# A change to a kernel

A Trainium2 kernel in raw Bass. Each change is traced through the code before it is run; then its result is given, and at the end why.

## The inputs

From the reference program:

~~~python
D_MODEL = 2048
BATCH = 1
SEQ = 256
DEPTH = 1
CHUNK = 64
Q_BLOCK = 2 * CHUNK
MIX_WIDTH = D_MODEL
ATTN_WIDTH = MIX_WIDTH // 2
ATTN_HEADS = 8
ATTN_HEAD_DIM = ATTN_WIDTH // ATTN_HEADS
LRU_WIDTH = MIX_WIDTH - ATTN_WIDTH
LRU_BLOCKS = 8
LRU_BLOCK_DIM = LRU_WIDTH // LRU_BLOCKS
CONV_WIDTH = 4
LRU_C = 8.0
OFF_Q = 0
OFF_K = OFF_Q + ATTN_WIDTH
OFF_V = OFF_K + ATTN_WIDTH
OFF_F = OFF_V + ATTN_WIDTH
OFF_LX = OFF_F + ATTN_HEADS
OFF_LY = OFF_LX + LRU_WIDTH
IN_COLS = OFF_LY + LRU_WIDTH
PEER_HEADS = 8
PEER_N_KEYS = 128
PEER_N_EXPERTS = PEER_N_KEYS * PEER_N_KEYS
PEER_QUERY_DIM = 256
PEER_HALF = PEER_QUERY_DIM // 2
PEER_TOPK = 16
PEER_TOKEN_BLOCK = 128
N_ADA = 6
EPS = 1e-6
DEPTH_2 = 2
N_A = DEPTH_2 // 2
N_B = DEPTH_2 - N_A
SSM_WIDTH = D_MODEL
SSM_GROUP = 16
SSM_GROUPS = SSM_WIDTH // SSM_GROUP
SSM_STATE = 64
N_HEADS = 16
N_KV = 4
HPG = N_HEADS // N_KV
HEAD_DIM = D_MODEL // N_HEADS
ATT_WIDTH = N_HEADS * HEAD_DIM
N_BRANCH = 3
CMP_LEN = 32
CMP_STRIDE = 16
def setup_inputs(seed=0):
    out = dict(first_inputs(seed))
    for name, value in second_inputs(seed + 1).items():
        if name != "x":
            out[name + "_2"] = value
    return out
def setup_inputs(seed=0):
    import zlib
    import numpy as np
    out = dict(_drawn_inputs(seed))
    spreads = {}
    factors = {'conv_b': 3.9,
     'lru_b_a': 8.0,
     'lru_b_x': 8.0,
     'g_attn_out': 2.811,
     'norm_g_2': 8.0,
     'mod_b_2': 8.0,
     'ssm_lam_re_2': 8.0,
     'ssm_b_re_2': 2.834,
     'ssm_b_im_2': 2.784,
     'ssm_c_re_2': 2.868,
     'ssm_c_im_2': 2.815,
     'ssm_b_glu_2': 8.0,
     'kv_norm_g_2': 8.0,
     'kv_mod_b_2': 8.0,
     'cmp_pe_2': 23.472,
     'cmp_b1_2': 39.889,
     'cmp_b2_2': 64.0,
     'final_norm_g_2': 8.179}
    for name, (base, spread) in spreads.items():
        noise = np.random.default_rng([zlib.crc32(name.encode()), seed]).standard_normal(out[name].shape)
        drawn = base * np.exp(spread * noise) if base else spread * noise
        out[name] = __import__('jax').numpy.asarray(drawn.astype(out[name].dtype))
    for name, factor in factors.items():
        out[name] = (out[name] * factor).astype(out[name].dtype)
    return out
~~~

## The kernel

This version passes the check below. Parts that the changes do not touch are left out, as marked.

~~~python
import concourse.bass as bass
from concourse import mybir
from contextlib import ExitStack
import numpy as np
F32 = mybir.dt.float32
F32R = mybir.dt.float32r
BF16 = mybir.dt.bfloat16
U32 = mybir.dt.uint32
I32 = mybir.dt.int32
ALU = mybir.AluOpType
ACT = mybir.ActivationFunctionType
AX = mybir.AxisListType.X
P = 128
T = 256
D = 2048
KT = D // P
R = 4
# ... lines 18 to 27 left out
KV = 4
HPG = 4
NCMP = (T - 32) // 16 + 1
CMP_L = 32
PAIRS = 64
# ... lines 33 to 35 left out
STAGES = dict(shift_scale=(4, 8, 0, 2), heads=(8, HEADS, 5, 3), w_out=(20, 2, 8, 12), topk=(8, 4, 4, 0),
              peer=(24, 16, 16, 8), ssm=(4, 8, 4, 0), glu=(8, 2, 8, 0), ssm_out=(8, 2, 8, 0), kv=(8, 3, 8, 0),
              nsa=(16, KV, 16, 0), w_o=(8, 2, 8, 0))
# ... lines 39 to 44 left out
DVE_K = 5
# ... lines 46 to 57 left out
def build(nc, a, debug=None):
    ctx = ExitStack()
    with ctx:
        def sb(name, shape, dt=F32):
            return ctx.enter_context(nc.sbuf_tensor(name, shape, dt))
        def sem(name):
            return ctx.enter_context(nc.semaphore(name))
        ring = sb("ring", [P, R, KT, P])
        x = sb("x", [P, KT, T])
        Hhi = sb("Hhi", [P, KT, T], F32R)
        Hlo = sb("Hlo", [P, KT, T], F32R)
        Ghi = sb("Ghi", [P, 8, T], F32R)
        Glo = sb("Glo", [P, 8, T], F32R)
# ... lines 71 to 77 stand in the diff
        ident = sb("ident", [P, P])
        ones = sb("ones", [P, T])
        iota_t = sb("iota_t", [P, T])
        cmp_neg = sb("cmp_neg", [P, 2, NCMP])
        cmp_one = sb("cmp_one", [P, 2, NCMP])
        in16 = sb("in16", [P, 8])
        par16 = sb("par16", [P, 2])
        in64 = sb("in64", [P, 2])
        neg64 = sb("neg64", [P, 2])
        ident16 = sb("ident16", [P, P], BF16)
# ... lines 88 to 94 left out
        banks = [ctx.enter_context(nc.psum_tensor(f"bank{i}", [P, 512], F32)) for i in range(4)]
        WA = ctx.enter_context(nc.psum_tensor("work_a", [P, 512], F32))
        WB = ctx.enter_context(nc.psum_tensor("work_b", [P, 512], F32))
        WC = ctx.enter_context(nc.psum_tensor("work_c", [P, 512], F32))
        def V(name, n=None):
            o = VOFF[name]
            return vec[:, o:o + (n or dict(VEC)[name])]
# ... lines 102 to 127 left out
        rowmax, rowsum, rowrec = r(2), r(2), r(2)
        sp8, lam_t = r(2, 8), r(3, 8)
        fl = r(6, T, parts=8)
        cm = r(2, T, parts=8)
# ... lines 132 to 138 stand in the diff
        r.at = 7 * T // 2
        weight = var[:, 0]
        eqB = var[:, 0, 0:P].bitcast(BF16).rearrange("p (b c) -> p b c", c=QW)
        Wd = r(2, QW, T)
# ... lines 143 to 164 left out
        Y = r(KT, T)
        SZ = r(KT, T)
        BB = r(2, KT, 64)
        theta = r(PAIRS + 4)
        mag = r(PAIRS)
# ... lines 170 to 172 left out
        Bst = r(2, 2, 2, 64)
        Cst = r(2, 2, 4, 2, 16)
        Us = r(2, T)
        tab = cond[:].rearrange("p (a b c d) -> p a b c d", a=2, b=2, c=2)
        ph, rn, Wr = sd, rstd, var
        P1, P2 = r(2, T), r(2, T)
        Z = r(2, 2, T)
        Q1, Q2 = r(2, T), r(2, T)
        X = r(2, 2, T)
# ... lines 182 to 218 left out
        slot_loaded = [sem(f"slot{i}_loaded") for i in range(R)]
        slot_free = [sem(f"slot{i}_free") for i in range(R)]
        bank_free = [sem(f"bank{i}_free") for i in range(4)]
# ... lines 222 to 225 left out
        def s(name):
            if name not in S:
                S[name] = sem(name)
            return S[name]
# ... lines 230 to 256 left out
        def loaded(eng, stage, i, pos):
            eng.wait_ge(slot_loaded[pos % R], 16 * (use_of(stage, i, pos) + 1))
        def product(eng, stage, i, gemm):
            eng.wait_ge(half_done, half_of(stage, i, gemm, 1) + 3)
        def half_chunk(pos, half, by_column=False):
            if by_column:
                return ring[:, pos % R].rearrange("p k n -> p (k n)")\
                    .rearrange("p (k n) -> p k n", k=8)[:, :, P * half:P * half + P]
            return ring[:, pos % R, 8 * half:8 * half + 8, :]
        @block.sync
        def _(sp):
            def load(stage, i, pos, src, first=False):
                if not first:
                    sp.wait_ge(slot_free[pos % R], 2 * use_of(stage, i, pos))
                sp.dma_start(ring[:, pos % R], src).then_inc(slot_loaded[pos % R], 16)
# ... lines 272 to 315 left out
            plain("nsa", a["w_qz"])
# ... lines 317 to 319 left out
            sp.wait_ge(s("stored"), 16)
        @block.tensor
        def _(pe):
# ... lines 323 to 332 stand in the diff
                        kk = 8 * half + k
                        mm(out, whi[:, half, k, :], rhs[0][:, kk, :], start=(kk == 0), stop=False)
                        mm(out, whi[:, half, k, :], rhs[1][:, kk, :], start=False, stop=False)
                    pe.wait_ge(s("lo_dve"), n + 1)
                    pe.wait_ge(s("lo_pool"), n + 1)
                    for k in range(8):
                        kk = 8 * half + k
                        last = mm(out, wlo[:, half, k, :], rhs[0][:, kk, :], start=False, stop=(kk == KT - 1))
                    last.then_inc(half_done, 1)
            def gemm_v(g, n_, bank, need):
                pe.wait_ge(bank_free[bank], need + 1)
                for dd in range(2):
# ... lines 345 to 352 left out
                    pe.wait_ge(s("lo_dve"), n + 1)
                    pe.wait_ge(s("lo_pool"), n + 1)
# ... lines 355 to 386 left out
            with pe.Fori(0, HEADS) as i:
# ... lines 388 to 422 left out
                mm(WA[:, P:T], Vr[:, 1, :], PT[:, 2, :], start=False, stop=True).then_inc(s("attn_in_psum"), 1)
# ... lines 424 to 473 left out
            with pe.Fori(0, 16) as g:
                for n in range(8):
                    gemm("peer", g, n, banks[n % 4][:, 0:T], n % 4, uses[n % 4] + 4 * g + n // 4)
                    if n % 4 == 2:
                        spread_unit(4 * g + 16 + n // 4, (WB, WC)[n // 4])
                for n in range(8):
                    gemm_v(g, n, n % 4, uses[n % 4] + 4 * g + 2 + n // 4)
                    if n % 4 == 2:
                        spread_unit(4 * g + 18 + n // 4, (WB, WC)[n // 4])
            for b in range(4):
                uses[b] += 64
            meet(pe, met)
            norm_sums("final")
            norm_sums("l0")
# ... lines 488 to 522 stand in the diff
            plain("glu")
            split_done("glu")
            plain("ssm_out")
# ... lines 526 to 556 left out
            for g in range(KV):
                last = nc.tensor.transpose(WA[0:NCMP, P * g:P * g + P], VCt[:, g, :], ident[:])
            last.then_inc(s("vc_in_psum"), 1)
            split_done("l1")
            for tt in range(2):
                for k in range(KT):
                    last = mm(WB[:, 64 * tt:64 * tt + 48], SQ[:, k, P * tt:P * tt + P], wg[:, k, :],
                              start=(k == 0), stop=(k == KT - 1))
            last.then_inc(s("gt_in_psum"), 1)
            meet(pe, met)
# ... lines 567 to 577 stand in the diff
                        for qt in range(2):
                            nk = P * (qt + 1)
                            out = (WA, WB)[br][:, P * qt:P * qt + nk]
                            mm(out, Qg[:, hh, P * qt:P * qt + P], KVT[:, (2 + 2 * br) * KV + g, 0:nk],
                               start=True, stop=False)
                            last = mm(out[:, P * qt:P * qt + P], ident16[:], causal16[:], start=False, stop=True)
                    for qt in range(2):
                        out = WC[:, 16 * qt:16 * qt + NCMP]
# ... lines 586 to 592 stand in the diff
                            nc.tensor.transpose((WA, WB)[br][:, P * b:P * b + P], Pn[:, br, b, :], ident[:])
# ... lines 594 to 600 stand in the diff
                        w = (WA, WB)[br]
                        mm(w[:, 0:P], Vg[:, br, 0, :], PTn[:, br, 0, :], start=True, stop=True)
                        mm(w[:, P:T], Vg[:, br, 0, :], PTn[:, br, 1, :], start=True, stop=False)
                        mm(w[:, P:T], Vg[:, br, 1, :], PTn[:, br, 2, :], start=False, stop=True)
# ... lines 605 to 611 stand in the diff
            split_done("o")
            plain("w_o")
            meet(pe, met)
            norm_sums("final2")
        @block.scalar
# ... lines 617 to 625 stand in the diff
                    if work is not None:
                        work(half)
# ... lines 628 to 634 stand in the diff
                n = NORMS[name]
                act.wait_ge(s("norm_src"), n + 1)
                for j in range(4):
# ... lines 638 to 648 left out
            for b in range(4):
                act.sem_inc(bank_free[b], 1)
            act.dma_start(cond[:], a["c"].broadcast_to([P, D])).then_inc(s("cond_loaded"), 16)
# ... lines 652 to 663 left out
            A(cond[:], cond[:], ACT.Silu).then_inc(s("cond_ready"), 1)
# ... lines 665 to 698 left out
            with act.Fori(0, HEADS) as i:
# ... lines 700 to 703 left out
                A(Kh, banks[0][:, T:2 * T], ACT.Copy).then_inc(bank_free[0], 1)
# ... lines 705 to 707 left out
                A(VTh, banks[1][:, 0:T], ACT.Copy).then_inc(bank_free[1], 1)
# ... lines 709 to 712 left out
                A(Pr[:, 1:3, :].rearrange("p a b -> p (a b)"), WA[:, P:3 * P], ACT.Exp, bias=rowmax[:, 1:2],
                  accum_out=rowsum[:, 1:2])
                act.drain().then_inc(s("exps_ready"), 1)
                act.wait_ge(s("vrows_in_psum"), i + 1)
                A(Vr.rearrange("p a b -> p (a b)"), WB[:, 0:T], ACT.Copy).then_inc(s("vrows_ready"), 1)
# ... lines 718 to 725 left out
                A(PT.rearrange("p a b -> p (a b)"), WB[:, 0:3 * P], ACT.Copy).then_inc(s("pt_ready"), 1)
# ... lines 727 to 732 left out
                A(LY, banks[3][:, 0:T], ACT.Gelu_apprx_tanh).then_inc(bank_free[3], 1)
# ... lines 734 to 737 left out
                A(M[:, bass.ds(i, 1), :], WA[:, 0:T], ACT.Copy).then_inc(s("attn_ready"), 1)
# ... lines 739 to 751 left out
            with act.Fori(0, 4) as i:
                for h in range(2):
# ... lines 754 to 757 left out
                    for half in range(2):
                        product(act, "topk", i, 2 * h + half)
                        A(Qp[:, half, :], banks[half][:, 0:T], ACT.Copy).then_inc(bank_free[half], 1)
# ... lines 761 to 770 left out
            act.dma_start(cond[:], a["c2"].broadcast_to([P, D])).then_inc(s("cond_loaded"), 16)
            act.sem_inc(s("wd_copied"), 2)
            act.wait_ge(s("cond_loaded"), 32)
            A(cond[:], cond[:], ACT.Silu).then_inc(s("cond_ready"), 1)
            def copy_unit(unit, bank, buf, tok):
                act.wait_ge(s("hot_used"), 2 * unit + 4)
                A(Wd[:, buf, :, bass.ds(tok, 16)],
                  bank[:].rearrange("p (t i) -> p i t", i=QW), ACT.Copy).then_inc(s("wd_copied"), 1)
# ... lines 779 to 781 left out
            with act.Fori(0, 2) as o:
                for par in range(2):
                    act.wait_ge(s("g_ready"), 64 * o + 32 * par + 1)
                    with act.Fori(0, 4) as q:
                        g = 8 * o + 4 * par + q
                        def hidden(n):
                            product(act, "peer", g, n)
                            act.wait_ge(s("gelu_free"), 8 * g + n + 1)
                            A(GL[:, n % 2, :], banks[n % 4][:, 0:T], ACT.Gelu_apprx_tanh).then_inc(bank_free[n % 4], 1)
                            act.drain().then_inc(s("gelu_ready"), 1)
                        for c in range(16):
                            def work(half):
# ... lines 794 to 814 left out
            def table(duo, col, n, free):
                for k in range(2):
                    A(ph[:, k, :], iota_t[:], ACT.Copy, scale=theta[:, bass.ds(col + k, 1)])
                act.drain()
                A(rn[:], ph[:], ACT.Copy, bias=MAGIC)
                act.drain()
                A(rn[:], rn[:], ACT.Copy, bias=-MAGIC).then_inc(s("phase_ready"), 1)
                act.wait_ge(s("frac_ready"), n + 1)
                if free is not None:
                    act.wait_ge(s("q_ready"), free)
                A(tab[:, duo, 1], ph[:], ACT.Sin, scale=TWO_PI)
                A(rn[:], ph[:], ACT.Abs)
# ... lines 827 to 847 stand in the diff
            with act.Fori(0, 2) as i:
                for g in range(9):
                    if g < 8:
                        high("glu", i, g, g)
                    if g > 0:
                        m = 8 * i + g - 1
                        product(act, "glu", i, g - 1)
                        act.wait_ge(s("glu_free"), m + 1)
                        A(glt[:, (g - 1) % 2, :], banks[(g - 1) % 4][:, 0:T], ACT.Sigmoid,
                          bias=V("b_glu")[:, bass.ds(m, 1)]).then_inc(bank_free[(g - 1) % 4], 1)
# ... lines 858 to 868 left out
            with act.Fori(0, 3) as i:
                for g in range(9):
                    if g < 8:
                        high("kv", i, g, g)
                    if g > 0:
                        product(act, "kv", i, g - 1)
                        A(KVT[:, bass.ds(8 * i + g - 1, 1), :], banks[(g - 1) % 4][:, 0:T], ACT.Copy)\
                            .then_inc(bank_free[(g - 1) % 4], 1)
                        act.drain().then_inc(s("kv_ready"), 1)
            for g in range(KV):
                act.wait_ge(s("vr_in_psum"), g + 1)
                A(VR[:, g].rearrange("p a b c -> p (a b c)"), (WA, WB)[g % 2][:], ACT.Copy).then_inc(s("vr_ready"), 1)
# ... lines 881 to 896 left out
            with act.Fori(0, KV) as g:
                def q_out(hh):
                    product(act, "nsa", g, hh)
                    A(Qg[:, hh, :], banks[hh][:, 0:T], ACT.Copy, scale=SCALE).then_inc(bank_free[hh], 1)
                    act.drain().then_inc(s("q_ready2"), 1)
                def z_silu(hh, br):
                    c = 4 + 3 * hh + br
                    product(act, "nsa", g, c)
                    A(SZn[:, hh % 2, br, :], banks[c % 4][:, 0:T], ACT.Silu).then_inc(bank_free[c % 4], 1)
                    act.drain().then_inc(s("sz_ready"), 1)
                high("nsa", g, 0, 0)
# ... lines 908 to 917 stand in the diff
                        A(Pn[:, br, 0, :], w[:, 0:P], ACT.Exp, bias=mx[:, 2 * br:2 * br + 1],
                          accum_out=sm[:, 2 * br:2 * br + 1])
                        A(Pn[:, br, 1:3, :].rearrange("p a b -> p (a b)"), w[:, P:3 * P], ACT.Exp,
                          bias=mx[:, 2 * br + 1:2 * br + 2], accum_out=sm[:, 2 * br + 1:2 * br + 2])
                    for qt in range(2):
# ... lines 923 to 940 stand in the diff
                    high("w_o", i, g, g)
            meet(act, met)
            act.sem_inc(s("norm_src"), 1)
            norm_squares("final2", x)
            norm_sqrt("final2")
        @block.vector
# ... lines 947 to 960 stand in the diff
                if half == 0:
# ... lines 962 to 970 stand in the diff
            def split(name, src, waits=None):
                for j in range(4):
                    if waits is not None:
                        dve.wait_ge(s(waits[0]), waits[1] + (j + 1) * waits[2])
                    v.tensor_copy(Hhi[:, 4 * j:4 * j + 4, :], src[:, 4 * j:4 * j + 4, :]).then_inc(s("hhi_ready"), 1)
                    if j >= 2:
                        dve.drain()
                        v.tensor_tensor(Hlo[:, 4 * j:4 * j + 4, :], src[:, 4 * j:4 * j + 4, :],
                                        Hhi[:, 4 * j:4 * j + 4, :].bitcast(F32), ALU.subtract)\
# ... lines 980 to 999 left out
            def modulated_gain(n, g, scale):
                v.tensor_scalar(gain[:, n, :], scale, 1.0, None, ALU.add)
                dve.drain()
# ... lines 1003 to 1009 stand in the diff
                dve.drain()
            def residual(stage, i, g, gate):
                product(dve, stage, i, g)
                m = 8 * i + g
                v.scalar_tensor_tensor(x[:, bass.ds(m, 1), :], banks[g % 4][:, 0:T], gate[:, bass.ds(m, 1)],
                                       x[:, bass.ds(m, 1), :], ALU.mult, ALU.add).then_inc(bank_free[g % 4], 1)
# ... lines 1016 to 1048 left out
            v.tensor_scalar(fl[:, 0, :], WB[0:8, 0:T], b_f[:, 0:1], None, ALU.add).then_inc(s("f_ready"), 1)
# ... lines 1050 to 1058 left out
            with dve.Fori(0, HEADS) as i:
# ... lines 1060 to 1065 left out
                v.tensor_copy(LX[:, 3:3 + T], banks[2][:, 0:T]).then_inc(bank_free[2], 1)
# ... lines 1067 to 1097 left out
                v.tensor_tensor(M[:, bass.ds(HEADS + i, 1), :], t1, LY, ALU.mult).then_inc(s("lru_done"), 1)
# ... lines 1099 to 1132 left out
            with dve.Fori(0, HEADS) as i:
                dve.wait_ge(s("s_in_psum"), i + 2)
                v.tensor_copy(S4.rearrange("p a b -> p (a b)"), WA[:]).then_inc(s("s_ready"), 1)
# ... lines 1136 to 1207 left out
            with dve.Fori(0, 2) as o:
                for par in range(2):
# ... lines 1210 to 1212 left out
                    with dve.Fori(0, 4) as q:
# ... lines 1214 to 1224 left out
                        def result(n):
# ... lines 1226 to 1230 left out
                            last.then_inc(bank_free[n % 4], 1)
                        for c in range(16):
                            def work(half):
# ... lines 1234 to 1245 left out
                            low("peer", g, c, 12 * (c // 8) + 3 * (c % 8 // 2) + c % 2, c >= 8, work)
# ... lines 1247 to 1250 left out
            norm_scale(x, x, V("g_final"))
            dve.drain().then_inc(s("norm_src"), 1)
            modulated_gain(2, V("g_l0"), mod[:, 112:128])
            norm_rstd("l0", D)
# ... lines 1255 to 1285 stand in the diff
                for g in range(9):
                    if g < 8:
                        low("glu", i, g, g)
                    if g > 0:
                        m = 8 * i + g - 1
                        dve.wait_ge(s("sig_ready"), m + 1)
                        v.tensor_tensor(Y[:, bass.ds(m, 1), :], glt[:, (g - 1) % 2, :], Y[:, bass.ds(m, 1), :], ALU.mult)
                        dve.drain().then_inc(s("glu_free"), 1)
                        v.tensor_tensor(SZ[:, bass.ds(m, 1), :], Y[:, bass.ds(m, 1), :], SZ[:, bass.ds(m, 1), :], ALU.mult)
# ... lines 1295 to 1304 left out
            with dve.Fori(0, 3) as i:
                for g in range(8):
                    low("kv", i, g, g)
            dve.wait_ge(s("w1b_used"), 2)
            v.tensor_tensor(b1e, WC[:, 128:130], V("cmp_b1"), ALU.add).then_inc(s("b1e_ready"), 1)
            norm_scale(SQ, x, gain[:, 4, :], "scaled_ready")
            split("l1", SQ, ("biased", 4 * KT, 4))
            meet(dve, met)
            gates = GT.rearrange("p t (b n) -> p t b n", b=3)
# ... lines 1314 to 1322 stand in the diff
                        v.tensor_reduce(mx[:, 2 * br:2 * br + 1], w[:, 0:P], AX, ALU.max)
                        v.tensor_reduce(mx[:, 2 * br + 1:2 * br + 2], w[:, P:3 * P], AX, ALU.max)
# ... lines 1325 to 1330 stand in the diff
                    for k, br in enumerate((1, 2, 0)):
                        v.tensor_tensor(rc[:, 2 * k:2 * k + 2], rc[:, 2 * k:2 * k + 2],
                                        gates[:, :, br, bass.ds(n, 1)].rearrange("p a b -> p (a b)"), ALU.mult)
                    dve.drain()
                    for br in range(2):
                        v.tensor_scalar(Pn[:, br, 0, :], Pn[:, br, 0, :], rc[:, 2 * br:2 * br + 1], None, ALU.mult)
                        v.tensor_scalar(Pn[:, br, 1:3, :], Pn[:, br, 1:3, :], rc[:, 2 * br + 1:2 * br + 2], None, ALU.mult)
                    for qt in range(2):
# ... lines 1339 to 1358 stand in the diff
            meet(dve, met)
            norm_rstd("final2", D)
            norm_scale(SQ, x, V("g_final2"))
            dve.drain().then_inc(s("out_ready"), 1)
        @block.gpsimd
        def _(pool):
            gp = nc.gpsimd
            met = [0]
            def low(stage, i, g, pos, by_column=False, first=DVE_K, between=None):
                for half in range(2):
                    n = half_of(stage, i, g, half)
                    pool.wait_ge(s("hi_ready"), n + 1)
                    gp.tensor_tensor(wlo[:, half, first:8], half_chunk(pos, half, by_column)[:, first:8],
                                     whi[:, half, first:8].bitcast(F32), ALU.subtract).then_inc(s("lo_pool"), 1)
                    if first == 0:
                        pool.drain().then_inc(s("lo_dve"), 1)
                    if half == 1:
                        pool.drain().then_inc(slot_free[pos % R], 2 if first == 0 else 1)
                    if between is not None:
                        between(half)
# ... lines 1379 to 1384 left out
            def split(name, src):
                for j in range(2):
                    pool.wait_ge(s("hhi_ready"), 4 * SPLITS[name] + j + 1)
                    gp.tensor_tensor(Hlo[:, 4 * j:4 * j + 4, :], src[:, 4 * j:4 * j + 4, :],
                                     Hhi[:, 4 * j:4 * j + 4, :].bitcast(F32), ALU.subtract).then_inc(s("h_ready"), 1)
# ... lines 1390 to 1500 left out
            with pool.Fori(0, 16) as g:
                for c in range(16):
# ... lines 1503 to 1505 left out
                    low("peer", g, c, 12 * (c // 8) + 3 * (c % 8 // 2) + c % 2, c >= 8, between=after)
            meet(pool, met)
            split("l0", SQ)
            pool.sem_inc(s("q_ready"), 4)
# ... lines 1510 to 1521 stand in the diff
                    pool.wait_ge(s("y_pair"), 4 * tile + 1)
                    for ri in range(2):
                        gp.tensor_tensor(Bst[:, t, ri], BB[:, ri, bass.ds(tile, 1), :].broadcast_to([P, 2, 64]),
                                         par16[:].unsqueeze(2).broadcast_to([P, 2, 64]), ALU.mult)
                    for ri in range(2):
                        gp.tensor_tensor(Cst[:, t, ri],
                                         CC[:, ri, bass.ds(4 * tile, 4), :].unsqueeze(2).broadcast_to([P, 4, 2, 16]),
# ... lines 1529 to 1536 stand in the diff
                        gp.tensor_tensor(Q1, Z[:, j % 2], tab[:, duo, 0, k:k + 1, :].broadcast_to([P, 2, T]), ALU.mult)
                        gp.tensor_tensor(Q2, Z[:, j % 2], tab[:, duo, 1, k:k + 1, :].broadcast_to([P, 2, T]), ALU.mult)
                        pool.drain()
                        pool.wait_ge(s("y_pair"), 4 * tile + j + 4)
# ... lines 1541 to 1548 stand in the diff
            plain("ssm_out")
            meet(pool, met)
            split("kv", SQ)
# ... lines 1552 to 1554 left out
            with pool.Fori(0, KV) as g:
                pool.wait_ge(s("on_in_psum"), 4 * g + 1)
                gp.tensor_copy(Vg, VR[:, bass.ds(g, 1)].rearrange("p g a b c -> p (g a) b c"))
# ... lines 1558 to 1632 left out
~~~

## The check

Each version is built for the chip and then run in the instruction-level simulator with its race detector on. The run must end, and the outputs must be finite and agree with the reference within bounds. A version can fail by a data race, a semaphore race, a deadlock, NaN or inf, wrong values, a read of memory that it has not written, or a refusal by the build. The simulator fills memory that was never written with NaN and refuses most reads of bytes that still belong to an earlier tile.

## Change 1, to the kernel above

~~~diff
--- before.py
+++ after.py
@@ -71,7 +71,9 @@
         whi = sb("whi", [P, 2, 8, P], F32R)
         wlo = sb("wlo", [P, 2, 8, P], F32R)
         vec = sb("vec", [P, NVEC])
-        mod = sb("mod", [P, 224])
+        mod_ab = sb("mod_ab", [P, 2, 224])
+        mod = mod_ab[:, 0]
+        sums = sb("sums", [P, R, 2])
         gain = sb("gain", [P, 5, KT])
         cond = sb("cond", [P, D])
         cst = sb("cst", [P, 2])
@@ -132,7 +134,6 @@
         SQ = Region(14472)(KT, T)
         itmp = Region(14472)(T, dt=I32)
         b_f = sb("b_f", [8, 1])
-        mod_b = sb("mod_b", [P, 224])
         r = Region()
         cols = r(2, T)
         parts = arena[:, 2 * T:7 * T // 2].bitcast(BF16).rearrange("p (a b) -> p a b", a=3)
@@ -323,10 +324,10 @@
             mm = nc.tensor.matmul
             met = [0]
             uses = [0, 0, 0, 0]
-            def gemm(stage, i, g, out, bank, need=None, rhs=(Hhi, Hlo)):
+            def gemm(stage, i, g, out, bank, need=None, rhs=(Hhi, Hlo), halves=(0, 1)):
                 if need is not None:
                     pe.wait_ge(bank_free[bank], need + 1)
-                for half in range(2):
+                for half in halves:
                     n = half_of(stage, i, g, half)
                     pe.wait_ge(s("hi_ready"), n + 1)
                     for k in range(8):
@@ -488,35 +489,43 @@
             split_done("l0")
             meet(pe, met)
             pe.sem_inc(s("bu_read"), 2)
-            with pe.Fori(0, 8) as i:
+            def u_gemm(i, t):
+                gemm("ssm", i, 2 * t, banks[2 * t % 4][:, 0:T], 2 * t % 4, uses[2 * t % 4] + i + t // 2)
+            def ssm_tile(i, t, last=False):
+                tile = 2 * i + t
+                def b_times_u(j):
+                    pe.wait_ge(s("bu_read"), 4 * tile + j + 1)
+                    for ri in range(2):
+                        done = mm((WA, WB)[j % 2][:, T * ri:T * ri + T],
+                                  Bst[32 * j:32 * j + 32, t, ri].rearrange("p a b -> p (a b)"),
+                                  Us[32 * j:32 * j + 32, t, :], start=True, stop=True, tile_position=(32 * j, 0))
+                    done.then_inc(s("bu_in_psum"), 1)
+                def c_times_x(j):
+                    pe.wait_ge(s("q_ready"), 4 + 4 * tile + j + 1)
+                    for ri in range(2):
+                        done = mm(WC[32 * j:32 * j + 32, 0:T], Cst[:, t, ri, j].rearrange("p a b -> p (a b)"),
+                                  X[:, j % 2, ri, :], start=(ri == 0), stop=(ri == 1), tile_position=(0, 32 * j))
+                    done.then_inc(s("y_pair"), 1)
+                pe.wait_ge(s("u_ready"), tile + 1)
+                pe.wait_ge(s("masks_built"), tile + 1)
+                b_times_u(0)
+                b_times_u(1)
+                gemm("ssm", i, 2 * t + 1, banks[2 * t + 1][:, 0:T], 2 * t + 1, uses[2 * t + 1] + i)
+                pe.wait_ge(s("y_read"), tile + 2)
+                c_times_x(0)
+                b_times_u(2)
+                c_times_x(1)
+                b_times_u(3)
+                if not last:
+                    u_gemm(i, t + 1)
+                c_times_x(2)
+                c_times_x(3)
+            u_gemm(0, 0)
+            with pe.Fori(0, 7) as i:
                 for t in range(2):
-                    tile = 2 * i + t
-                    gemm("ssm", i, 2 * t, banks[2 * t][:, 0:T], 2 * t, uses[2 * t] + i)
-                    def b_times_u(j):
-                        pe.wait_ge(s("bu_read"), 4 * tile + j + 1)
-                        for ri in range(2):
-                            last = mm((WA, WB)[j % 2][:, T * ri:T * ri + T],
-                                      Bst[32 * j:32 * j + 32, t, ri].rearrange("p a b -> p (a b)"),
-                                      Us[32 * j:32 * j + 32, t, :], start=True, stop=True, tile_position=(32 * j, 0))
-                        last.then_inc(s("bu_in_psum"), 1)
-                    def c_times_x(j):
-                        pe.wait_ge(s("q_ready"), 4 + 4 * tile + j + 1)
-                        for ri in range(2):
-                            last = mm(WC[32 * j:32 * j + 32, 0:T], Cst[:, t, ri, j].rearrange("p a b -> p (a b)"),
-                                      X[:, j % 2, ri, :], start=(ri == 0), stop=(ri == 1), tile_position=(0, 32 * j))
-                        last.then_inc(s("y_pair"), 1)
-                    pe.wait_ge(s("u_ready"), tile + 1)
-                    pe.wait_ge(s("masks_built"), tile + 1)
-                    b_times_u(0)
-                    b_times_u(1)
-                    gemm("ssm", i, 2 * t + 1, banks[2 * t + 1][:, 0:T], 2 * t + 1, uses[2 * t + 1] + i)
-                    pe.wait_ge(s("y_read"), tile + 2)
-                    c_times_x(0)
-                    b_times_u(2)
-                    c_times_x(1)
-                    b_times_u(3)
-                    c_times_x(2)
-                    c_times_x(3)
+                    ssm_tile(i, t)
+            for t in range(2):
+                ssm_tile(7, t, last=(t == 1))
             for b in range(4):
                 uses[b] += 8
             split_done("y")
@@ -567,11 +576,13 @@
             with pe.Fori(0, KV) as g:
                 for hh in range(HPG):
                     gemm("nsa", g, hh, banks[hh][:, 0:T], hh, uses[hh] + 4 * g)
+                def z_half(z, half):
+                    c = 4 + z
+                    gemm("nsa", g, c, banks[c % 4][:, 0:T], c % 4, uses[c % 4] + 4 * g + c // 4 if half == 0 else None,
+                         halves=(half,))
+                z_half(0, 0)
                 for hh in range(HPG):
                     n = 4 * g + hh
-                    def z_chunk(br):
-                        c = 4 + 3 * hh + br
-                        gemm("nsa", g, c, banks[c % 4][:, 0:T], c % 4, uses[c % 4] + 4 * g + c // 4)
                     pe.wait_ge(s("q_ready2"), n + 1)
                     pe.wait_ge(s("combined"), n + 1)
                     for br in range(2):
@@ -586,7 +597,10 @@
                         mm(out, Qg[:, hh, P * qt:P * qt + P], KC[:, g, :], start=True, stop=False)
                         last = mm(out, ident[:], cmp_neg[:, qt, :], start=False, stop=True)
                     last.then_inc(s("sn_in_psum"), 1)
-                    z_chunk(0)
+                    z_half(3 * hh, 1)
+                    z_half(3 * hh + 1, 0)
+                    z_half(3 * hh + 1, 1)
+                    z_half(3 * hh + 2, 0)
                     pe.wait_ge(s("probs2"), n + 1)
                     for br in range(2):
                         for b in range(3):
@@ -594,7 +608,7 @@
                     for qt in range(2):
                         last = nc.tensor.transpose(WC[0:NCMP, P * qt:P * qt + P], Pc[:, qt, :], ident[:])
                     last.then_inc(s("ptn_in_psum"), 1)
-                    z_chunk(1)
+                    z_half(3 * hh + 2, 1)
                     pe.wait_ge(s("ptn_ready"), n + 1)
                     pe.wait_ge(s("vg_ready"), g + 1)
                     for br in range(2):
@@ -605,7 +619,8 @@
                     for qt in range(2):
                         last = mm(WC[:, P * qt:P * qt + P], VCg[0:NCMP, :], PTc[0:NCMP, qt, :], start=True, stop=True)
                     last.then_inc(s("on_in_psum"), 1)
-                    z_chunk(2)
+                    if hh < HPG - 1:
+                        z_half(3 * hh + 3, 0)
             for b in range(4):
                 uses[b] += 16
             meet(pe, met)
@@ -617,9 +632,10 @@
         def _(act):
             A = nc.scalar.activation
             met = [0]
-            def high(stage, i, g, pos, by_column=False, work=None):
-                loaded(act, stage, i, pos)
-                for half in range(2):
+            def high(stage, i, g, pos, by_column=False, work=None, halves=(0, 1)):
+                if 0 in halves:
+                    loaded(act, stage, i, pos)
+                for half in halves:
                     n = half_of(stage, i, g, half)
                     act.wait_ge(half_done, n + 1)
                     A(whi[:, half], half_chunk(pos, half, by_column), ACT.Copy).then_inc(s("hi_ready"), 1)
@@ -628,7 +644,7 @@
             def vec_sum(stage, i, pos, n, col, half):
                 act.wait_ge(s("prod_ready"), 2 * (POOL_VEC0[stage] + POOL_VECS[stage] * i + n) + half + 1)
                 w = ring[:, pos % R, 8 * half:8 * half + 8, :].rearrange("p k n -> p (k n)")
-                A(w, w, ACT.Copy, accum_out=(mod, mod_b)[half][:, bass.ds(col, 1)])
+                A(w, w, ACT.Copy, accum_out=mod_ab[:, half, bass.ds(col, 1)])
                 if half == 1:
                     act.drain().then_inc(slot_free[pos % R], 2)
             def norm_squares(name, src):
@@ -827,21 +843,31 @@
                 act.drain()
                 A(tab[:, duo, 0], rn[:], ACT.Sin, scale=-TWO_PI, bias=cst[:, 1:2])
                 act.drain().then_inc(s("table_ready"), 1)
+            def u_out(i, t):
+                product(act, "ssm", i, 2 * t)
+                act.wait_ge(s("y_read"), 2 * i + t + 1)
+                A(Us[:, t % 2, :], banks[2 * t % 4][:, 0:T], ACT.Copy).then_inc(bank_free[2 * t % 4], 1)
+                act.drain().then_inc(s("u_ready"), 1)
+            def ssm_tile(i, t, last=False):
+                tile = 2 * i + t
+                high("ssm", i, 2 * t + 1, 2 * t + 1)
+                if not last:
+                    high("ssm", i, 2 * t + 2, 2 * t + 2)
+                product(act, "ssm", i, 2 * t + 1)
+                A(SZ[:, bass.ds(tile, 1), :], banks[2 * t + 1][:, 0:T], ACT.Silu).then_inc(bank_free[2 * t + 1], 1)
+                if not last:
+                    table(0, 4 * tile + 4, 2 * tile + 2, 4 + 4 * tile + 2)
+                    u_out(i, t + 1)
+                    table(1, 4 * tile + 6, 2 * tile + 3, 4 + 4 * tile + 4)
+            high("ssm", 0, 0, 0)
             for duo in range(2):
                 table(duo, 2 * duo, duo, None)
-            with act.Fori(0, 8) as i:
+            u_out(0, 0)
+            with act.Fori(0, 7) as i:
                 for t in range(2):
-                    tile = 2 * i + t
-                    high("ssm", i, 2 * t, 2 * t)
-                    high("ssm", i, 2 * t + 1, 2 * t + 1)
-                    product(act, "ssm", i, 2 * t)
-                    act.wait_ge(s("y_read"), tile + 1)
-                    A(Us[:, t, :], banks[2 * t][:, 0:T], ACT.Copy).then_inc(bank_free[2 * t], 1)
-                    act.drain().then_inc(s("u_ready"), 1)
-                    product(act, "ssm", i, 2 * t + 1)
-                    A(SZ[:, bass.ds(tile, 1), :], banks[2 * t + 1][:, 0:T], ACT.Silu).then_inc(bank_free[2 * t + 1], 1)
-                    for duo in range(2):
-                        table(duo, 4 * tile + 4 + 2 * duo, 2 * tile + 2 + duo, 4 + 4 * tile + 2 * duo + 2)
+                    ssm_tile(i, t)
+            for t in range(2):
+                ssm_tile(7, t, last=(t == 1))
             act.wait_ge(s("y_read"), KT + 2)
             for j in range(4):
                 A(Y[:, 4 * j:4 * j + 4, :], Y[:, 4 * j:4 * j + 4, :], ACT.Gelu_apprx_tanh).then_inc(s("y_gelu"), 1)
@@ -908,10 +934,14 @@
                 for hh in range(1, HPG):
                     high("nsa", g, hh, hh)
                     q_out(hh - 1)
-                high("nsa", g, 4, 4)
+                def z_high(z, half):
+                    high("nsa", g, 4 + z, 4 + z, halves=(half,))
+                z_high(0, 0)
                 q_out(HPG - 1)
+                z_high(0, 1)
                 for hh in range(HPG):
                     n = 4 * g + hh
+                    z_high(3 * hh + 1, 0)
                     act.wait_ge(s("negmax2"), n + 1)
                     for br in range(2):
                         w = (WA, WB)[br]
@@ -923,18 +953,21 @@
                         A(Pc[:, qt, :], WC[:, 16 * qt:16 * qt + NCMP], ACT.Exp, bias=mx[:, 4 + qt:5 + qt],
                           accum_out=sm[:, 4 + qt:5 + qt])
                     act.drain().then_inc(s("exps2"), 1)
-                    high("nsa", g, 5 + 3 * hh, 5 + 3 * hh)
+                    z_high(3 * hh + 1, 1)
                     z_silu(hh, 0)
+                    z_high(3 * hh + 2, 0)
+                    z_high(3 * hh + 2, 1)
+                    z_silu(hh, 1)
                     act.wait_ge(s("ptn_in_psum"), n + 1)
                     for br in range(2):
                         A(PTn[:, br].rearrange("p a b -> p (a b)"), (WA, WB)[br][:, 0:3 * P], ACT.Copy)
                     A(PTc[0:NCMP].rearrange("p a b -> p (a b)"), WC[0:NCMP, 0:T], ACT.Copy)
                     act.drain().then_inc(s("ptn_ready"), 1)
-                    high("nsa", g, 6 + 3 * hh, 6 + 3 * hh)
-                    z_silu(hh, 1)
                     if hh < HPG - 1:
-                        high("nsa", g, 7 + 3 * hh, 7 + 3 * hh)
+                        z_high(3 * hh + 3, 0)
                     z_silu(hh, 2)
+                    if hh < HPG - 1:
+                        z_high(3 * hh + 3, 1)
             meet(act, met)
             with act.Fori(0, 2) as i:
                 for g in range(8):
@@ -947,14 +980,16 @@
         def _(dve):
             v = nc.vector
             met = [0]
-            def low(stage, i, g, pos, by_column=False, work=None):
-                for half in range(2):
+            def low(stage, i, g, pos, by_column=False, work=None, tiles=DVE_K, halves=(0, 1)):
+                for half in halves:
                     n = half_of(stage, i, g, half)
                     dve.wait_ge(s("hi_ready"), n + 1)
-                    v.tensor_tensor(wlo[:, half, 0:DVE_K], half_chunk(pos, half, by_column)[:, 0:DVE_K],
-                                    whi[:, half, 0:DVE_K].bitcast(F32), ALU.subtract).then_inc(s("lo_dve"), 1)
+                    v.tensor_tensor(wlo[:, half, 0:tiles], half_chunk(pos, half, by_column)[:, 0:tiles],
+                                    whi[:, half, 0:tiles].bitcast(F32), ALU.subtract).then_inc(s("lo_dve"), 1)
+                    if tiles == 8:
+                        dve.drain().then_inc(s("lo_pool"), 1)
                     if half == 1:
-                        dve.drain().then_inc(slot_free[pos % R], 1)
+                        dve.drain().then_inc(slot_free[pos % R], 2 if tiles == 8 else 1)
                     if work is not None:
                         work(half)
             def vec_sum(stage, i, pos, col, half):
@@ -962,9 +997,10 @@
                     loaded(dve, stage, i, pos)
                 w = ring[:, pos % R, 8 * half:8 * half + 8, :].rearrange("p k n -> p (k n)")
                 v.tensor_tensor_reduce(w, w, cond[:, D // 2 * half:D // 2 * half + D // 2], 1.0, 0.0, ALU.mult, ALU.add,
-                                       accum_out=(mod, mod_b)[half][:, bass.ds(col, 1)])
+                                       accum_out=sums[:, pos % R, half:half + 1])
                 if half == 1:
                     dve.drain().then_inc(slot_free[pos % R], 2)
+                    v.tensor_copy(mod_ab[:, :, bass.ds(col, 1)], sums[:, pos % R, :].unsqueeze(2))
             def whole_vec(stage, i, pos, col):
                 for half in range(2):
                     vec_sum(stage, i, pos, col, half)
@@ -1003,7 +1039,8 @@
                 v.tensor_tensor(gain[:, n, :], gain[:, n, :], g, ALU.mult)
                 dve.drain()
             def take_mod(lo, hi):
-                v.tensor_tensor(mod[:, lo:hi], mod[:, lo:hi], mod_b[:, lo:hi], ALU.add)
+                dve.drain()
+                v.tensor_tensor(mod[:, lo:hi], mod[:, lo:hi], mod_ab[:, 1, lo:hi], ALU.add)
                 dve.drain()
                 v.tensor_tensor(mod[:, lo:hi], mod[:, lo:hi],
                                 vec[:, VOFF["b_ada"] + lo:VOFF["b_ada"] + hi], ALU.add)
@@ -1255,31 +1292,46 @@
             norm_scale(SQ, x, gain[:, 2, :], "scaled_ready")
             split("l0", SQ, ("biased", 2 * KT, 4))
             meet(dve, met)
-            with dve.Fori(0, 8) as i:
+            def fraction(n):
+                dve.wait_ge(s("phase_ready"), n + 1)
+                v.tensor_tensor(ph[:], ph[:], rn[:], ALU.subtract)
+                dve.drain().then_inc(s("frac_ready"), 1)
+            def ssm_tile(i, t, last=False):
+                tile = 2 * i + t
+                low("ssm", i, 2 * t + 1, 2 * t + 1, tiles=8)
+                for j in range(4):
+                    duo, k = j // 2, j % 2
+                    bu = (WA, WB)[j % 2][:].rearrange("p (a b) -> p a b", a=2)
+                    dve.wait_ge(s("table_ready"), 2 * tile + duo + 1)
+                    dve.wait_ge(s("bu_in_psum"), 4 * tile + j + 1)
+                    v.tensor_tensor(P1, bu, tab[:, duo, 0, k:k + 1, :].broadcast_to([P, 2, T]), ALU.mult)
+                    v.tensor_tensor(P2, bu, tab[:, duo, 1, k:k + 1, :].broadcast_to([P, 2, T]), ALU.mult)
+                    dve.drain().then_inc(s("bu_read"), 1)
+                    v.tensor_tensor(Wr[:, 0, :], P1[:, 0, :], P2[:, 1, :], ALU.add)
+                    v.tensor_tensor(Wr[:, 1, :], P1[:, 1, :], P2[:, 0, :], ALU.subtract)
+                    dve.drain()
+                    dve.wait_ge(s("q_ready"), 4 + 4 * tile + j - 1)
+                    m = mag[:, bass.ds(4 * tile + j, 1)].broadcast_to([P, T])
+                    for ri in range(2):
+                        v.tensor_tensor_scan(Z[:, j % 2, ri, :], m, Wr[:, ri, :], 0.0, ALU.mult, ALU.add)
+                    dve.drain().then_inc(s("z_ready"), 1)
+                    if j == 2 and not last:
+                        low("ssm", i, 2 * t + 2, 2 * t + 2, tiles=8)
+                        fraction(2 * tile + 2)
+                if not last:
+                    fraction(2 * tile + 3)
+                dve.wait_ge(s("y_pair"), 4 * tile + 9)
+                v.scalar_tensor_tensor(Y[:, bass.ds(tile, 1), :], Us[:, t, :], V("ssm_d")[:, bass.ds(tile, 1)],
+                                       WC[:, 0:T], ALU.mult, ALU.add)
+                dve.drain().then_inc(s("y_read"), 1)
+            low("ssm", 0, 0, 0, tiles=8)
+            fraction(0)
+            fraction(1)
+            with dve.Fori(0, 7) as i:
                 for t in range(2):
-                    tile = 2 * i + t
-                    low("ssm", i, 2 * t, 2 * t)
-                    low("ssm", i, 2 * t + 1, 2 * t + 1)
-                    for j in range(4):
-                        duo, k = j // 2, j % 2
-                        bu = (WA, WB)[j % 2][:].rearrange("p (a b) -> p a b", a=2)
-                        dve.wait_ge(s("table_ready"), 2 * tile + duo + 1)
-                        dve.wait_ge(s("bu_in_psum"), 4 * tile + j + 1)
-                        v.tensor_tensor(P1, bu, tab[:, duo, 0, k:k + 1, :].broadcast_to([P, 2, T]), ALU.mult)
-                        v.tensor_tensor(P2, bu, tab[:, duo, 1, k:k + 1, :].broadcast_to([P, 2, T]), ALU.mult)
-                        dve.drain().then_inc(s("bu_read"), 1)
-                        v.tensor_tensor(Wr[:, 0, :], P1[:, 0, :], P2[:, 1, :], ALU.add)
-                        v.tensor_tensor(Wr[:, 1, :], P1[:, 1, :], P2[:, 0, :], ALU.subtract)
-                        dve.drain()
-                        dve.wait_ge(s("q_ready"), 4 + 4 * tile + j - 1)
-                        m = mag[:, bass.ds(4 * tile + j, 1)].broadcast_to([P, T])
-                        for ri in range(2):
-                            v.tensor_tensor_scan(Z[:, j % 2, ri, :], m, Wr[:, ri, :], 0.0, ALU.mult, ALU.add)
-                        dve.drain().then_inc(s("z_ready"), 1)
-                    dve.wait_ge(s("y_pair"), 4 * tile + 9)
-                    v.scalar_tensor_tensor(Y[:, bass.ds(tile, 1), :], Us[:, t, :], V("ssm_d")[:, bass.ds(tile, 1)],
-                                           WC[:, 0:T], ALU.mult, ALU.add)
-                    dve.drain().then_inc(s("y_read"), 1)
+                    ssm_tile(i, t)
+            for t in range(2):
+                ssm_tile(7, t, last=(t == 1))
             split("y", Y, ("y_gelu", 0, 1))
             dve.sem_inc(s("glu_free"), 2)
             with dve.Fori(0, 2) as i:
@@ -1314,9 +1366,13 @@
             with dve.Fori(0, KV) as g:
                 for hh in range(HPG):
                     low("nsa", g, hh, hh)
-                low("nsa", g, 4, 4)
+                def z_low(z, half):
+                    low("nsa", g, 4 + z, 4 + z, halves=(half,))
+                z_low(0, 0)
+                z_low(0, 1)
                 for hh in range(HPG):
                     n = 4 * g + hh
+                    z_low(3 * hh + 1, 0)
                     dve.wait_ge(s("sn_in_psum"), n + 1)
                     for br in range(2):
                         w = (WA, WB)[br]
@@ -1325,6 +1381,7 @@
                     v.tensor_reduce(mx[:, 4:6], WC[:, 0:32].rearrange("p (a b) -> p a b", a=2)[:, :, 0:NCMP], AX, ALU.max)
                     dve.drain()
                     v.tensor_scalar(mx, mx, -1.0, None, ALU.mult).then_inc(s("negmax2"), 1)
+                    z_low(3 * hh + 1, 1)
                     dve.wait_ge(s("exps2"), n + 1)
                     v.reciprocal(rc, sm)
                     dve.drain()
@@ -1339,20 +1396,22 @@
                         v.scalar_tensor_tensor(Pc[:, qt, :], Pc[:, qt, :], rc[:, 4 + qt:5 + qt], cmp_one[:, qt, :],
                                                ALU.mult, ALU.mult)
                     dve.drain().then_inc(s("probs2"), 1)
-                    low("nsa", g, 5 + 3 * hh, 5 + 3 * hh)
-                    low("nsa", g, 6 + 3 * hh, 6 + 3 * hh)
+                    z_low(3 * hh + 2, 0)
+                    z_low(3 * hh + 2, 1)
                     if hh < HPG - 1:
-                        low("nsa", g, 7 + 3 * hh, 7 + 3 * hh)
+                        z_low(3 * hh + 3, 0)
                     dve.wait_ge(s("sz_ready"), 3 * n + 3)
                     dve.wait_ge(s("on_in_psum"), n + 2)
                     v.tensor_tensor(ot[:, 0, :], WA[:, 0:T], SZn[:, hh % 2, 1, :], ALU.mult)
                     v.tensor_tensor(ot[:, 1, :], WB[:, 0:T], SZn[:, hh % 2, 2, :], ALU.mult)
                     v.tensor_tensor(ot[:, 2, :], WC[:, 0:T], SZn[:, hh % 2, 0, :], ALU.mult)
-                    dve.drain()
+                    dve.drain().then_inc(s("combined"), 1)
                     v.tensor_tensor(ot[:, 0, :], ot[:, 0, :], ot[:, 1, :], ALU.add)
                     dve.drain()
                     v.tensor_tensor(O[:, bass.ds(n, 1), :], ot[:, 0, :], ot[:, 2, :], ALU.add)
-                    dve.drain().then_inc(s("combined"), 1)
+                    dve.drain()
+                    if hh < HPG - 1:
+                        z_low(3 * hh + 3, 1)
             meet(dve, met)
             split("o", O)
             plain_residual("w_o", mod[:, 176:192])
@@ -1510,12 +1569,6 @@
             pool.sem_inc(s("y_pair"), 5)
             pool.sem_inc(s("y_read"), 2)
             meet(pool, met)
-            def fraction(n):
-                pool.wait_ge(s("phase_ready"), n + 1)
-                gp.tensor_tensor(ph[:], ph[:], rn[:], ALU.subtract)
-                pool.drain().then_inc(s("frac_ready"), 1)
-            fraction(0)
-            fraction(1)
             with pool.Fori(0, 8) as i:
                 for t in range(2):
                     tile = 2 * i + t
@@ -1529,8 +1582,6 @@
                                          (in64, neg64)[ri][:].unsqueeze(1).unsqueeze(3).broadcast_to([P, 4, 2, 16]),
                                          ALU.mult)
                     pool.drain().then_inc(s("masks_built"), 1)
-                    low("ssm", i, 2 * t, 2 * t)
-                    low("ssm", i, 2 * t + 1, 2 * t + 1)
                     for j in range(4):
                         duo, k = j // 2, j % 2
                         pool.wait_ge(s("z_ready"), 4 * tile + j + 1)
@@ -1541,8 +1592,6 @@
                         gp.tensor_tensor(X[:, j % 2, 0, :], Q1[:, 0, :], Q2[:, 1, :], ALU.subtract)
                         gp.tensor_tensor(X[:, j % 2, 1, :], Q2[:, 0, :], Q1[:, 1, :], ALU.add)
                         pool.drain().then_inc(s("q_ready"), 1)
-                        if j % 2 == 1:
-                            fraction(2 * tile + 2 + duo)
             split("y", Y)
             plain("glu")
             split("glu", SZ)
~~~

### Trace

**Step 1, the hunks in order.**
- `mod` becomes the view `mod_ab[:, 0]` of a [P, 2, 224] tensor; `sums` [P, R, 2] is new; `mod_b` goes.
- PE `gemm` gains `halves`.
- PE ssm: `u_gemm` of the next tile moves before `c_times_x(2)`; seven loop trips plus two peeled tiles.
- PE nsa: z chunks split into halves (banks 0-3).
- ACT `high` gains `halves`; ACT `vec_sum` writes `mod_ab`.
- ACT ssm: `u_out`, tables reordered, last tile peeled; ACT nsa: z halves, `z_silu` moved.
- DVE `low` gains `tiles`, `halves`; with 8 tiles it also raises `lo_pool` and gives `slot_free` 2.
- DVE `vec_sum` goes through `sums`; `take_mod` gets a leading drain.
- DVE ssm: takes all of `low` and `fraction`; DVE nsa: z halves, `combined` earlier.
- Pool ssm: `fraction` and `low` removed.

**Step 2, the modulation sums.** DVE writes `sums[:, pos % R, half:half + 1]`, drains at half 1, then copies [P, 2, 1] from `sums[...].unsqueeze(2)` to `mod_ab[:, :, ds(col, 1)]`, also [P, 2, 1]. The Trainium skill's VectorE page says a read-after-write between two consecutive DVE ops with no semaphore between them was read stale. Both accumulators precede the drain, so the copy reads settled data. The copy comes after that drain, so who settles it before `mod[:, lo:hi]` is read? The new `dve.drain()` at the head of `take_mod` does.
Can the next vector on the same slot overwrite `sums` before the copy reads it? Both run on DVE, and between the copy and the next accumulator write to the same slot DVE executes an explicit drain: that of another slot's `vec_sum` or of `low`. ACT writes other columns. The footprint grows by 32 bytes, and the full total cannot be formed. Hidden lines that might still name `mod_b` are not visible.

**Step 3, numbering in ssm.** STAGES gives ssm 4 positions, 8 trips and 4 gemms. The next u chunk from t=1 is `("ssm", i, 4)`, which is chunk 0 of trip i+1 if `half_of` and `use_of` are linear. Their bodies are left out. Slot 4 % 4 = 0 matches. Bank: `2 * t % 4` = 0 with need `uses[0] + i + 1`, the same as trip i+1. Bank 0 is used for tiles 0, 2, .., 14, 8 times, so `uses[b] += 8` still holds.

**Step 4, ssm halves.** Call the halves of u_k 4k, 4k+1 and of z_k 4k+2, 4k+3. `product` waits +3, so `half_done` starts two ahead, and `high` of m needs half m-2 finished.
PE order: u_0; B0, B1 of tile 0; z_0; C0 B2 C1 B3; u_1; C2 C3.
ACT order: high u_0, tables, `u_out`; high z_0, high u_1 (m=4 needs half 2, the z_0 gemm).
DVE: low u_0, fractions 0 and 1, low z_0, j=0..2, low u_1. All three see the same sequence. The z_0 gemm needs `low` z_0, which comes first in DVE's tile, so ACT proceeds.

**Step 5, is there a cycle around `fraction`?** Tile 0: DVE after j=2 waits `phase_ready` 3. ACT raises it at the start of table(0), after the z_0 silu, which needs only the z_0 gemm. ACT then waits `frac_ready` 3 and `q_ready` 6 (Pool's j=0,1), both reachable: Pool's j=1 needs `y_pair` 5, the initial value. Then `u_out` needs u_1 done. PE reaches it after B3, which waits `bu_read` 4 (2 + j=0,1), and `low` u_1 was done at j=2. C1 before it needs `q_ready` 6.
Then table(1) raises `phase_ready` 4, which DVE awaits after j=3. DVE j=3 needs only `bu_in_psum` 4 and `q_ready` 6. Table(1) next waits `q_ready` 8, which is Pool's j=3, following z_ready 4 and `y_pair` 7 (C1). No cycle.

**Step 6, middle and last tiles.** Tile 7: B0 waits `u_ready` 8, raised in ACT's tile 6; `bu_read` 29 is met by tile 6's j=2 (2+27). C0 waits `y_read` 9, DVE's end of tile 6. Tile 14 is peeled with t=0 and still prepares u_15 by `u_gemm(7, 1)`, bank 2, need uses+7. Tile 15 has `last=True` on PE, ACT and DVE, so u_16, fractions 32 and 33 and tables 32 and 33 vanish together. ACT then waits `y_read` 18 = 2+16.

**Step 7, buffers in ssm.** `u_out` of tile k+1 writes `Us[:, (t+1) % 2]` after `y_read` k+2, so tile k-1 has been read by PE and DVE. Does table(0) overwrite entries DVE still reads? `q_ready` 4+4k+2 follows Pool's j=1, which follows DVE's scan. `ph` and `rn` alternate by `phase_ready` and `frac_ready`, with DVE draining. WA and WB are guarded by `bu_read`, WC by `y_read`. Pool's mask writes still wait for `y_pair` 4k+1, meaning tile k-2 finished.

**Step 8, semaphore owners.** In ssm only DVE raises `lo_pool`; Pool's peer increments precede `meet`. Could Pool's glu increment mix with them? Pool first runs `split("y", Y)`, which waits `hhi_ready`, raised by DVE after tile 15. `slot_free` still gets 2 per chunk, after DVE saw `hi_ready`, hence after ACT read the slot.

**Step 9, nsa by halves.** Relative halves m=2z+h. First head, PE: 0, scores, 1,2,3,4, probs transposes, 5, PV, 6. ACT: high 0,1,2, exps, 3, silu z0, 4,5, silu z1, PT copies, 6, silu z2, 7. DVE: low 0,1,2, max, 3, probs, 4,5,6, combine, 7.
High 2 needs half 0, done before the scores. High 3 needs half 1: PE runs it right after the scores. PE's half 4 waits for low 4, which DVE issues after raising `probs2`; high 4 needs half 2, high 5 half 3. High 6 comes after `ptn_ready`, needing half 4; PE does 5 beforehand, and low 5 precedes low 6. DVE's `sz_ready` 3 needs z2, half 5. Middle head hh=1 repeats this with offset 6: high 8 needs half 6, which PE runs after `on_in_psum`. Head 3 ends at half 23 before its PV; nothing is left over, as `if hh < HPG - 1` guards all three engines. Pool's opening wait `on_in_psum` 4g+1 concerns finished heads. Its following lines are left out.

**Step 10, nsa data.** `gemm` waits the bank at half 0 only: `c // 4` matches silu z-4 for z of 4 and more, and `q_out(z)` for z = 0..3. An open accumulation in bank c%4 across scores touches WA, WB, WC only; zero regions are per bank by the PSUM page of the Trainium skill. `combined` now fires on the drain after all three `ot` products have read WA, WB and WC, which is what PE needs. O is drained afterwards, before `meet` and `split("o", O)`. `SZn[hh % 2]` is rewritten two heads later, and z0 of head hh+2 comes after `negmax2` of that head, later than the earlier combine. `loaded` is still waited at half 0 of each chunk.

**Step 11, weighing.** Nothing followed to a failure. The riskiest new access is ACT's table write into `tab` with DVE now serving `fraction`, closed by `act.wait_ge(s("q_ready"), free)` and the `frac_ready` wait. What remains is the hidden `half_of`/`use_of` for chunk 4, a hidden use of `mod_b`, and 32 bytes of space. The forecast is that the check will be passed.

Verdict before the run: it passes the check (chance of passing: 87 in 100).

### Result

The version passed the check.

## Why change 1 passed

A near version deadlocked:

~~~text
DeadlockException: Deadlock detected!
simulate(): machine quiescent with 42 timeline(s) still parked — deadlock:
  core 0 I-15706: parked on SemWait { wait: SyncWait { sync_type: semaphore, id: 120, ant_name: Some("hi_ready"), wait_mode: sem_ge_imm, wait_value: Some(657), wait_reg: None }, receive_overhead_ns: 7 }
  core 0 I-18362: parked on SemWait { wait: SyncWait { sync_type: semaphore, id: 199, ant_name: Some("z_ready"), wait_mode: sem_ge_reg, wait_value: None, wait_reg: Some("Pool_tmp_18325") }, receive_overhead_ns: 35 }
[cut]
~~~

From that version to this one:

~~~diff
--- before.py
+++ after.py
@@ -844,6 +844,4 @@
                 A(tab[:, duo, 0], rn[:], ACT.Sin, scale=-TWO_PI, bias=cst[:, 1:2])
                 act.drain().then_inc(s("table_ready"), 1)
-            for duo in range(2):
-                table(duo, 2 * duo, duo, None)
             def u_out(i, t):
                 product(act, "ssm", i, 2 * t)
@@ -863,4 +861,6 @@
                     table(1, 4 * tile + 6, 2 * tile + 3, 4 + 4 * tile + 4)
             high("ssm", 0, 0, 0)
+            for duo in range(2):
+                table(duo, 2 * duo, duo, None)
             u_out(0, 0)
             with act.Fori(0, 7) as i:
~~~

The move of `low` and `fraction` from Pool onto DVE makes the start of the ssm stage the easiest place to break. DVE now runs `low("ssm", 0, 0, 0, tiles=8)` before `fraction(0)`. That `low` waits for `hi_ready`, which ACT raises in `high("ssm", 0, 0, 0)`. `table(0, ...)` on ACT waits for `frac_ready` 1, which `fraction(0)` raises. ACT must therefore run `high` before the two `table` calls, and this version does.

The near version ran the tables first. ACT waited for `frac_ready`, DVE sat in `low` waiting for `hi_ready`, and the increment stood behind ACT's own wait. The message fits. One instruction is parked on `hi_ready` 657, likely the first ssm half on DVE or PE; the message names no engine for it. A Pool instruction is parked on `z_ready`, which DVE never reached. The cut list does not show ACT's wait.

In the kernel before the change, Pool ran `fraction(0)` and `fraction(1)` ahead of any ssm `low`, so tables before `high` were safe there. Inside the loop both engines keep matching orders: `high` of the next u chunk precedes `table(0, ...)` on ACT, and `low` of it precedes `fraction(2 * tile + 2)` on DVE. The deciding rule, from the code: each engine passes its waits in program order, so no wait may depend on an increment behind another engine's wait for something that itself stands behind the first wait.

On a chip. No chip run of this version is shown, and a pass in the simulator leaves that open.

The trace in hindsight. The forecast was right. Step 5 recounted the in-loop waits between `table`, `fraction`, `q_ready` and `bu_read` correctly, which covers the loop but not the prologue, where the near version failed. The prologue was only listed in step 4 ("high u_0, tables, `u_out`" against "low u_0, fractions 0 and 1"). Its cycle was never tested, and step 11 closed the `fraction` risk with `q_ready` and `frac_ready` rather than with the place of `high`. One statement in step 5 is too narrow: DVE's j=3 does not need only `bu_in_psum` 4 and `q_ready` 6, because it also waits for `table_ready` 2. The prologue's `table(1, ...)` raises that, so the conclusion stands. Steps 3 and 9 rested on the left-out `half_of` and `use_of`. The pass settles, for the simulator, the doubts about chunk 4, a hidden `mod_b` and the 32 bytes.

To carry over. When work that answers a handshake moves to another engine's queue, check the prologue as well as the loop: list what now stands before it on that queue, and confirm the partner issues what that needs before its own wait.
